# A change to a kernel

A Trainium2 kernel in raw Bass. Each change is traced through the code before it is run; then its result is given, and at the end why.

## The inputs

From the reference program:

~~~python
D_MODEL = 1024
BATCH = 1
SEQ = 512
DEPTH = 2
GRID_W = 64
CTX_LEN = 256
HEAD_DIM = 64
GLA_HEADS = 4
NA_HEADS = 6
SWA_HEADS = 6
SWA_KV_HEADS = 2
GLA_W = GLA_HEADS * HEAD_DIM
NA_W = NA_HEADS * HEAD_DIM
SWA_W = SWA_HEADS * HEAD_DIM
SWA_KV_W = SWA_KV_HEADS * HEAD_DIM
MIX_WIDTH = GLA_W + NA_W + SWA_W
GLA_RANK = 16
GLA_TAU = 16.0
GLA_CHUNK = 64
NA_KH = 8
NA_KW = 16
NA_QW = 16
NA_CB = NA_KW + NA_QW
SWA_WINDOW = 128
SWA_BLOCK = 128
ROPE_THETA = 10000.0
NORM_EPS = 1e-6
D_FF = -(-8 * D_MODEL // (3 * 256)) * 256
IN_SPLITS = (GLA_W, GLA_W, GLA_W, GLA_W, GLA_RANK, GLA_RANK, NA_W, NA_W, NA_W, SWA_W, SWA_KV_W, SWA_KV_W)
IN_WIDTH = sum(IN_SPLITS)
D_MIX = D_MODEL
ATT_HEADS = 8
ATT_HEAD_DIM = 64
ATT_WIDTH = ATT_HEADS * ATT_HEAD_DIM
MLSTM_HEADS = 4
MLSTM_HEAD_DIM = 128
MLSTM_WIDTH = MLSTM_HEADS * MLSTM_HEAD_DIM
Q_RANK = 256
N_IDX_HEADS = 8
IDX_DIM = 64
INDEX_TOPK = 256
Q_BLOCK = 128
MLSTM_CHUNK = 64
CONV_WIDTH = 4
EPS = 1e-6
IN_COLS = sum(IN_SPLITS_2)
def setup_inputs(seed=0):
    out = dict(first_inputs(seed))
    for name, value in second_inputs(seed + 1).items():
        if name != "x":
            out[name + "_2"] = value
    return out
def setup_inputs(seed=0):
    import zlib
    import numpy as np
    out = dict(_drawn_inputs(seed))
    spreads = {}
    factors = {'gla_norm': 3.992,
     'na_rpb': 24.297,
     'swa_sink': 64.0,
     'conv_b_2': 22.198,
     'b_igate_2': 64.0,
     'mlstm_out_norm_2': 4.411,
     'q_latent_norm_2': 5.448,
     'attn_out_norm_2': 5.861,
     'ffn_norm_post_2': 2.776}
    for name, (base, spread) in spreads.items():
        noise = np.random.default_rng([zlib.crc32(name.encode()), seed]).standard_normal(out[name].shape)
        drawn = base * np.exp(spread * noise) if base else spread * noise
        out[name] = jnp.asarray(drawn.astype(out[name].dtype))
    for name, factor in factors.items():
        out[name] = (out[name] * factor).astype(out[name].dtype)
    return out
~~~

## The kernel

This version passes the check below. Parts that the changes do not touch are left out, as marked.

~~~python
from contextlib import ExitStack
import numpy as np
import concourse.bass as bass
from concourse import mybir
F32 = mybir.dt.float32
F32R = mybir.dt.float32r
I32 = mybir.dt.int32
ALU = mybir.AluOpType
ACT = mybir.ActivationFunctionType
AX = mybir.AxisListType.X
PT = 128
D = 1024
# ... lines 13 to 163 left out
def layer(nc, T, w, sems, second, with_ctx, nxt, start_loads=(), following=None, squares=False, gained=None, rescaled=False, store=None):
    X, P, SC, WR, CN, GB, SM = T["X"], T["P"], T["SC"], T["W"], T["C"], T["G"], T["SM"]
    PS, PSA = T["PS"], T["PSA"]
    S = sems
# ... lines 168 to 184 left out
    EX = T["E"]
# ... lines 186 to 235 left out
    mod_units = []
    beside = {}
    def unit(src, k, n, split=True):
        if split:
            split_of.append(len(weight_units))
        slot = slots[len(weight_units) % LAND]
        dst = slot[0:src.shape[0], 0:n] if k == 1 else slot[:, 0:k * n].rearrange("p (k n) -> p k n", n=n)
        weight_units.append((dst, src, (k, n), split))
    def cols(wt, a, n, k0, k1, split=True):
        unit(wt[:, a:a + n].rearrange("(k p) n -> p k n", p=PT)[:, k0:k1], k1 - k0, n, split)
    n_slots = 4 * len(chunks)
    beside_slot = [min(m, n_slots - 1 - (31 - m) // 2) for m in range(32)]
    for j, (a, n, _) in enumerate(chunks):
        for k in range(0, KD, 2):
            cols(w["w_in"], a, n, k, k + 2)
            slot = 4 * j + k // 2
            for m in range(32):
                if start_loads and beside_slot[m] == slot:
                    c, k = 4 + m // 4, 2 * (m % 4)
                    mod_units.append(len(weight_units))
                    unit(w["w_mod"][PT * k:PT * (k + 2), 512 * c:512 * (c + 1)].rearrange("(k p) n -> p k n", p=PT), 2, 512, split=False)
            if second and slot == 8:
                cols(w["w_qidx_up"], 0, 512, 0, 2, split=False)
    if second:
        cols(w["w_q_up"], 0, 512, 0, 2, split=False)
    else:
        bias_units = [len(weight_units) + j for j in range(6)]
        for j in range(6):
            unit(w["bias"][j], 1, UNIT, split=False)
    for j in range(2):
        for k in range(0, KD, 2):
            k = k if second else (k + 2) % KD
            cols(w["w_out"], 512 * j, 512, k, k + 2)
    for m0, m1 in PARTS:
        for m in range(m0, m1):
            for n, a in w["gate_up"]:
                cols(w[n], a + PT * m, PT, 0, KD)
                first_of_two = n == w["gate_up"][0][0] and a == w["gate_up"][0][1]
                beside[len(weight_units) - 1] = []
                if m in (2, 3, 4):
                    beside[len(weight_units) - 1] = [2 * m - 3 if first_of_two else 2 * m - 2]
                elif m and not first_of_two:
                    beside[len(weight_units) - 1] = ([0] if m == 1 else [m + 2] if m > m0 else []) + ([m + 3] if m == m1 - 1 and m + 3 < 24 else [])
        for half in range(2):
            for k, kn in pairs_of(m0, m1):
                cols(w["w_down"], 512 * half, 512, k, kn)
    n_of = {j: s_ for s_, j in enumerate(split_of)}
    early_units = []
    if following:
        n = W_IN2_FIRST if following["second"] else 428
        early_units = [(slots[i][:, 0:2 * n].rearrange("p (k n) -> p k n", n=n),
                        following["w"]["w_in"][:, 0:n].rearrange("(k p) n -> p k n", p=PT)[:, 2 * i:2 * i + 2]) for i in range(LAND)]
    def landed(eng, j):
        n = j // LAND + (1 if start_loads else 0)
        if n:
            eng.wait_ge(S["landed%d" % (j % LAND)], 16 * n)
    def unit_free(sp, j):
        if weight_units[j][3]:
            sp.wait_ge(S["w_low"], n_of[j] + 1)
        else:
            name, n = release[j]
            sp.wait_ge(S[name], n)
    def free_for_norm(B):
        return [(len(B.past) + 4 + i) % 8 for i in range(4)]
    def norm_banks(which, free):
        return Banks([PS[i] for i in free], "turned%d" % which, S, {"d": "normed_low%d" % which})
    def mods_of(m, by):
        if not nxt:
            return []
        if by == "a":
            return [(2 * m - 1, 0, 4)] if m in (1, 2, 3) else [(m + 2, 2, 4)] if m else []
        return [(2 * m, 0, 4)] if m < 3 else [(m + 3, 0, 2)] if m + 3 < 24 else []
    def sums_of(m, by):
        return [i // 2 for i, _, k1 in mods_of(m, "a") if i % 2 and k1 == 4] if by == "d" else []
    def mod_source(w_mod, i):
        return w_mod[512 * (i % 2):512 * (i % 2 + 1), 512 * (i // 2):512 * (i // 2 + 1)].rearrange("(k p) n -> p k n", p=PT)
    def banks():
        return Banks(PS, "filled", S, {"a": "emptied_act", "d": "emptied_dve"})
    def projection_banks():
        return Banks(PS[0:6], "projected", S, {"a": "kept_act", "d": "kept_dve"})
    def out_banks():
        return Banks(PS[0:6], "out_filled", S, {"d": "out_added"})
    def gla_banks():
        return Banks(PS[6:8], "gla_turned", S, {"d": "gla_low"})
    def side_banks():
        return Banks(PS[6:8], "side", S, {"d": "side_added", "a": "side_kept"})
    units = []
    if not second:
        QN = SC[:, 1536:3840].rearrange("p (f n) -> p f n", n=TOK)
        KN = SC[:, 7680:9984].rearrange("p (f n) -> p f n", n=TOK)
        QS = SC[:, 3840:6144].rearrange("p (f n) -> p f n", n=TOK)
        KS = SC[:, 9984:10752]
        SB = [SC[:, a:a + 640] for a in (0, 640, 6144, 6784)]
        PB = [SC[:, a:a + 640] for a in (10752, 11392)] + [EX[:, 640 * i:640 * (i + 1)] for i in range(2)]
        SPREAD = EX[:, 1280:1664]
        MASKS = SC[:, 12288:12288 + M_N]
        SQ = SC[:, 12288:13824]
        RT = [T["E"][:, 768 * i:768 * (i + 1)] for i in range(2)]
        GATHERED = [pr(t, N_V, 384) for t in range(CTX_T, NT)] + [pr(t, G_K, 384) for t in range(CTX_T, NT)]
        for t in range(O0, CTX_T):
            for h in range(NA_H):
                b, f = 64 * (h % 2), h // 2
                units.append(dict(q=QN[b:b + 64, f, t * 128:(t + 1) * 128], at=0, keys=[(0, KN[b:b + 64, f, 0:256])], n=256,
                                  bias=slots[bias_units[0] % LAND][:, 0:256], table=0, sink=None, slot=h, size=6,
                                  v=[pr(s, N_V + 64 * h, 64) for s in range(CTX_T)], y=pr(t, N_Q, 384)))
        for n in range(4):
            v = (0, 1, 1, 2)[n]
            start = min(max(16 * n - 8, 0), 32)
            for h in range(NA_H):
                b, f = 64 * (h % 2), h // 2
                near = KN[b:b + 64, f, 256:768].rearrange("p (r c) -> p r c", c=64)[:, :, start:start + 32]
                zeros = slots[bias_units[2 * v + h // 3] % LAND]
                both = bass.AP(tensor=zeros.tensor, offset=zeros.offset, ap=[list(zeros.ap[0]), [256 * (h % 3 + 1), 2], [1, 256]])
                units.append(dict(q=QN[b:b + 64, f, 256 + 128 * n:384 + 128 * n], at=0, keys=[(0, KN[b:b + 64, f, 0:256]), (256, near)],
                                  n=512, bias=both, table=2 * v + h // 3, sink=None, slot=h, size=6,
                                  v=[pr(s, N_V + 64 * h, 64) for s in range(CTX_T)]
                                  + [GATHERED[2 * n + i][:, 64 * h:64 * h + 64] for i in range(2)], y=pr(CTX_T + n, N_Q, 384)))
        for t in OUT_T:
            for i in range(SWA_H):
                h, b, f = 3 * (i % 2) + i // 2, 64 * (i % 2), i // 2
                u = dict(q=QS[b:b + 64, f, t * 128:(t + 1) * 128], at=256, keys=[(256, KS[b:b + 64, 0:256])], n=256,
                         bias=MASKS[:, 0:256], table=None, sink=h, slot=h, size=6,
                         v=[pr(s, S_V + 64 * (i % 2), 64) for s in range(CTX_T)], y=pr(t, S_Q, 384))
                if t >= CTX_T:
                    lo, hi = max(t - 1, CTX_T), min(t + 2, NT)
                    u["keys"].append((512, KS[b:b + 64, lo * 128:hi * 128]))
                    u["n"] += 128 * (hi - lo)
                    a = M_FIRST if t == CTX_T else M_IN
                    u["bias"] = MASKS[:, a:a + u["n"]]
                    u["v"] += [pr(s, S_V + 64 * (i % 2), 64) for s in range(lo, hi)]
                units.append(u)
        na_groups = 4 + CTX_T - O0
        all_groups = na_groups + len(OUT_T)
        n_of_table = [max(i for i, u in enumerate(units) if u["table"] == j) + 1 for j in range(6)]
    else:
        RT = [X[:, 1280 + 256 * i:1536 + 256 * i] for i in range(2)]
        MK = X[:, 0:1280]
        MKO = [0, 128, 384, 768]
        CQ = SC[:, 8192:9216].rearrange("p (k n) -> p k n", k=2)
        KIT = SC[:, 9216:9728]
        QIT = SC[:, 9728:11264].rearrange("p (t f n) -> p t f n", t=3, n=PT)
        QQI = [SC[:, 12288 + 512 * i:12800 + 512 * i] for i in range(3)]
        RL = QQI + [P[:, 14208:14720]]
        SUMS = [None, SC[:, 11264:11776], X[:, 1280:1664], SC[:, 11264:11776]]
        WK = SC[:, 11776:12288]
        CSN = SC[:, 13824:14080].rearrange("p (t c f) -> p t c f", t=4, c=2)
        ANG = [P[:, 16384 + 128 * i:16512 + 128 * i] for i in range(3)]
        RTP = [P[:, 16024:16280], P[:, 16768:17024]]
        KID = P[:, 13696:14208].rearrange("p (t n) -> p t n", n=128)
        QQ = SC[:, 0:2048].rearrange("p (t n) -> p t n", n=512)
        QTT = SC[:, 2048:4096].rearrange("p (t f n) -> p t f n", t=4, n=PT)
        KTT = SC[:, 4096:6144].rearrange("p (f n) -> p f n", n=512)
        SB = [SC[:, 6144 + 512 * i:6656 + 512 * i] for i in range(4)]
        PB = [SC[:, a:a + 512] for a in (9728, 10240, 10752, 12288)]
        pairs = [(0, 2), (1, 3), (4, 6), (5, 7)]
        ml_units = []
        for n in range(LAT_T):
            for h in range(ATT_H):
                b, f, nk = 64 * (h % 2), h // 2, 128 * (n + 1)
                units.append(dict(q=QTT[b:b + 64, n, f, :], at=0, keys=[(0, KTT[b:b + 64, f, 0:nk])], n=nk,
# ... lines 396 to 467 left out
    with nc.Block() as block:
        @block.tensor
        def _(pe):
            B = banks()
            mine = dict(part=0)
            def warm(n, i=None):
                if i is None:
                    i = len(B.past) % 8
                    B.free(pe, i)
                for _ in range(n):
                    pe.matmul(PS[i], ident, CN[:, C_TRI:C_TRI + 512], start=True, stop=True)
# ... lines 479 to 493 left out
            def product(ah, al, tt, off, n, k0, k1, by, ready=None, B=B, after=None, behind=None, low="emptied_dve", between=None, order=None):
# ... lines 495 to 497 left out
                for k, kn in order:
                    wh, wl = next_unit()
                    for first in range(k, kn) if ready and low and k < 2 else (k,):
# ... lines 501 to 503 left out
                        elif ready:
# ... lines 505 to 608 left out
            if start_loads:
                warm(4)
# ... lines 611 to 613 left out
                warm(3)
# ... lines 615 to 622 left out
                    there[2 + kk] = turn_norm(turned0, IN_T, 2 + kk)
            def turn_beside(slot):
                if not start_loads and slot < 2:
                    for f in (4 + 2 * slot, 5 + 2 * slot):
                        there[f] = turn_norm(turned0, IN_T, f)
            def turn_aside(by, blocks):
                bank = side.fill(pe, by)
                for i, x in enumerate(blocks):
                    mm = pe.transpose(bank[:, i * PT:(i + 1) * PT], x, ident)
                mm.then_inc(S["side"], 1)
            def index_beside(slot):
                if not second:
                    return
                if slot == 6:
                    pe.wait_ge(S["cq"], 1)
                    for k in range(2):
                        turn_aside("d", [pr(t, A_C + 128 * k, 128) for t in IN_T])
                elif slot == 7:
                    pe.wait_ge(S["key_rope"], 1)
                    turn_aside("a", [KID[:, n, :] for n in range(LAT_T)])
                elif slot in (8, 9):
                    if slot == 8:
                        pe.wait_ge(S["side_added"], 2)
                        index_weights.append(next_unit())
                        release.append(("side", side.filled_so_far() + 3))
                    for n in ((1, 2) if slot == 8 else (3,)):
                        bank = side.fill(pe, "a")
                        for k in range(2):
                            mm = pe.matmul(bank[:, :], CQ[:, k, n * PT:(n + 1) * PT], index_weights[0][:, k, :], start=(k == 0), stop=(k == 1))
                        mm.then_inc(S["side"], 1)
                elif slot in (11, 12, 13):
                    n = slot - 10
                    pe.wait_ge(S["index_rope"], n)
                    turn_aside("a", [QQI[n - 1][:, 128 * f:128 * f + 128] for f in range(4)])
                elif slot in (14, 15):
                    pe.wait_ge(S["side_kept"], 9)
                    two = [side.fill(pe, "a") for _ in range(2)]
                    for q in range(2):
                        for p in range(2):
                            h = pairs[2 * (slot - 14) + p][q]
                            b, f = 64 * (h % 2), h // 2
                            mm = pe.matmul(two[p][:, 256 * q:256 * q + 256], QIT[b:b + 64, 0, f, :], KIT[b:b + 64, 0:256], start=True, stop=True)
                            if q:
                                mm.then_inc(S["side"], 1)
                elif 16 <= slot < 24:
                    n = 2 if slot < 20 else 3
                    for h in (2 * (slot % 4), 2 * (slot % 4) + 1):
                        b, f = 64 * (h % 2), h // 2
                        bank = side.fill(pe, "a")
                        pe.matmul(bank[:, 0:128 * (n + 1)], QIT[b:b + 64, n - 1, f, :], KIT[b:b + 64, 0:128 * (n + 1)],
                                  start=True, stop=True).then_inc(S["side"], 1)
            index_weights = []
            PB6, side = projection_banks(), side_banks()
            for j, (a, n, tt) in enumerate(chunks):
                if j == 1 and not start_loads:
                    turned0.all_emptied(pe)
                product(HH, HL, tt, (0, GOFF), n, 0, KD, lambda i: keeps[i % 2], None if j else there, PB6,
                        lambda i: (turn_beside(4 * j + i), mods_beside(4 * j + i), gates_beside(4 * j + i), index_beside(4 * j + i)), None if j else B,
                        "emptied_dve" if start_loads else "normed_low0", None if j else turn_between)
            mods_beside(n_slots)
            PB6.all_emptied(pe)
            B.all_emptied(pe)
            side.all_emptied(pe)
            def softmax_attention():
                def scores(p):
                    if p >= 1:
                        pe.wait_ge(S["mix_max"], 2 * p)
                    a, b = units[2 * p], units[2 * p + 1]
                    for (at, ka), (_, kb) in zip(a["keys"], b["keys"]):
                        cnt = ka.size() // ka.shape[0]
                        pe.matmul(PSA[:, at:at + cnt], a["q"], ka, start=True, stop=True)
                        mm = pe.matmul(PSA[:, 1024 + at:1024 + at + cnt], b["q"], kb, start=True, stop=True)
                    mm.then_inc(S["mix_scores"], 1)
                def turned(i):
                    nb = units[i]["n"] // PT
                    pe.wait_ge(S["mix_exp"], i + 1)
                    if i >= 2:
# ... lines 700 to 706 stand in the diff
                        mm = pe.transpose(dst, SB[i % 4][:, j * PT:(j + 1) * PT], ident)
                    mm.then_inc(S["mix_turn"], 1)
                def values(i):
                    u = units[i]
                    pe.wait_ge(S["mix_turned_dve" if i % 2 == 0 else "mix_turned_act"], i // 2 + 1)
                    if u["n"] > 512:
                        pe.wait_ge(S["mix_fifth"], n_fifth(units, i + 2 - i % 2))
                    g = group_of(units, i)
                    if g and first_of_group(units, i):
                        pe.wait_ge(S["mix_out"], g)
                    out = PS[7][:, 64 * u["slot"]:64 * u["slot"] + 64]
                    for j, v in enumerate(u["v"]):
                        mm = pe.matmul(out, PB[i % 4][:, j * PT:(j + 1) * PT], v, start=(j == 0), stop=(j == len(u["v"]) - 1))
                    mm.then_inc(S["mix_values"], 1)
                spread = [0]
                def values_of_two(p):
                    for i in (2 * p, 2 * p + 1):
                        pe.wait_ge(S["mix_turned_dve" if i % 2 == 0 else "mix_turned_act"], i // 2 + 1)
                    if units[2 * p]["n"] > 512:
                        pe.wait_ge(S["mix_fifth"], n_fifth(units, 2 * p + 2))
                    g = group_of(units, 2 * p)
                    if g and first_of_group(units, 2 * p):
                        pe.wait_ge(S["mix_out"], g)
                    blocks = len(units[2 * p]["v"])
                    for j in range(blocks):
                        for i in (2 * p, 2 * p + 1):
                            h, v = units[i]["slot"], units[i]["v"][j]
                            mm = pe.matmul(PS[7][64 * (h % 2):64 * (h % 2) + 64, 128 * (h // 2):128 * (h // 2) + 128], v,
                                           PB[i % 4][:, j * PT:(j + 1) * PT], start=(j == 0), stop=(j == blocks - 1))
# ... lines 736 to 746 stand in the diff
                warm(2)
                B.all_emptied(pe)
                scores(0)
# ... lines 750 to 757 stand in the diff
                    if p < len(units) // 2:
                        turned(2 * p)
                        turned(2 * p + 1)
                    if p and second:
                        values(2 * p - 2)
                        values(2 * p - 1)
                    elif p:
                        values_of_two(p - 1)
                if second:
                    pe.wait_ge(S["mix_out"], group_of(units, len(units) - 1) + 1)
            def mlstm_attention():
                def tops(h):
                    if h >= 2:
                        pe.wait_ge(S["ml_exp"], 4 * (h - 1))
                        pe.wait_ge(S["ml_masked"], h - 1)
                    pe.matmul(PS[h % 2], CN[0:4, C_SEL + 128 * h:C_SEL + 128 * (h + 1)], TOP[1][:, 256:768],
                              start=True, stop=True).then_inc(S["ml_tops"], 1)
                def scores(g):
                    h, s_ = ml_units[g]
                    if g >= 2:
                        pe.wait_ge(S["ml_prob"], g - 1)
                    pe.matmul(PS[2 + g % 2][:, 0:512 - 128 * s_], QK[:, 4 + h, 128 * s_:128 * (s_ + 1)], QK[:, h, 128 * s_:512],
                              start=True, stop=True).then_inc(S["ml_scores"], 1)
                def values(g):
                    h, n = ml_units[g]
                    pe.wait_ge(S["ml_prob"], g + 1)
                    if h >= 2 and n == 0:
                        pe.wait_ge(S["ml_out"], h - 1)
                    for s_ in range(n + 1):
                        at = ml_at[s_] + 128 * (n - s_)
                        mm = pe.matmul(OUT[h % 2][:, n, 0:129], PTT[h % 2][:, at:at + 128], VA[:, s_, h, :], start=(s_ == 0), stop=(s_ == n))
                    mm.then_inc(S["ml_values"], 1)
                pe.wait_ge(S["conv"], 6)
                warm(4)
                B.all_emptied(pe)
                pe.wait_ge(S["row_tops"], 1)
                pe.wait_ge(S["conv_silu"], 8)
                tops(0)
                scores(0)
                for g, (h, s_) in enumerate(ml_units):
                    if s_ == 0 and h + 1 < ML_H:
                        tops(h + 1)
                    if g + 1 < len(ml_units):
                        scores(g + 1)
                    if g == 0:
                        pe.wait_ge(S["v_ones"], 2)
                    values(g)
                pe.wait_ge(S["ml_out"], ML_H)
            if not second:
                for a, cnt, r in spans(IN_T):
                    bank = B.fill(pe, "d")
                    for i in range(cnt // PT):
                        mm = pe.transpose(bank[0:32, i * PT:(i + 1) * PT], pr(a // PT + i, G_Z, 32), ident)
                    mm.then_inc(S["filled"], 1)
                B.all_emptied(pe)
                pe.wait_ge(S["z_ones"], 1)
                pe.wait_ge(S["z_loaded"], 16 * len(z_loads))
                for t in IN_T:
                    bank = B.fill(pe, turn[t % 2])
                    pe.matmul(bank[:, :], ZT[:, t * PT:(t + 1) * PT], WZ, start=True, stop=True).then_inc(S["filled"], 1)
                for f in range(2):
                    turn_columns(lambda t: pr(t, G_Q + 128 * f, 128), ["d"], OUT_T)
                    turn_columns(lambda t: pr(t, G_K + 128 * f, 128), ["d"])
                if start_loads:
                    mod_columns((6, 7, 8, 9))
                    mod_gates((4, 5, 10, 11), R)
                pe.wait_ge(S["log_decay"], 1)
                for d in (1, 0):
                    for f in range(2):
                        for a, cnt, r in spans(IN_T):
                            bank = B.fill(pe, "a")
                            for i in range(cnt // PT):
                                mm = pe.matmul(bank[:, i * PT:(i + 1) * PT], LA[:, a // PT + i, d * 256 + f * 128:d * 256 + f * 128 + 128],
                                               CN[:, C_TRI + 128 * d:C_TRI + 128 * (d + 1)], start=True, stop=True)
                            mm.then_inc(S["filled"], 1)
                for t in IN_T:
                    bank = B.fill(pe, "a")
# ... lines 835 to 839 left out
                warm(4)
                pe.wait_ge(S["k_end"], 1)
                for d in range(2):
                    for c in range(NCH):
                        par, t, i = c % 2, c // 2, c // 2
                        b = PS[3 * par + (6 * d + i) // 4]
# ... lines 846 to 851 left out
                warm(6, 6)
                pe.wait_ge(S["states"], 1)
                def products(n):
# ... lines 855 to 857 left out
                    for d in range(2):
                        for f in range(2):
                            for hp in range(2):
                                mm = pe.matmul(PS[2 * (n % 2) + hp][:, (d * 2 + f) * 128:(d * 2 + f + 1) * 128],
# ... lines 862 to 865 left out
                for n, t in enumerate(OUT_T):
# ... lines 867 to 870 left out
                    for hp in range(2):
                        for f in range(2):
                            for par in range(2):
                                c = 2 * t + par
                                dirs = [d for d in range(2) if c != first[d]]
                                for d in dirs:
                                    mm = pe.matmul(PS[6 + hp][64 * par:64 * par + 64, 64 * f:64 * f + 64],
# ... lines 878 to 880 left out
                    for h in range(GLA_H):
                        mm = pe.matmul(PS[4 + n % 2][:, 64 * h:64 * h + 64], AM[n % 2][:, h, :], pr(t, G_V + 64 * h, 64), start=True, stop=True)
# ... lines 883 to 901 left out
                def turn_gla():
                    pe.wait_ge(S["mix_out"], all_groups)
# ... lines 904 to 915 left out
                warm(7, 6)
                OB.all_emptied(pe)
            else:
# ... lines 919 to 960 left out
                warm(12)
# ... lines 962 to 971 left out
                warm(11)
# ... lines 973 to 1039 left out
            if following:
                warm(11 if second else 4 if with_ctx else 9)
            assert len(release) == len(weight_units)
        @block.sync
        def _(sp):
# ... lines 1045 to 1055 left out
            for j, (dst, src, _, _) in enumerate(weight_units):
# ... lines 1057 to 1082 left out
                elif not start_loads:
                    continue
                sp.dma_start(dst, src).then_inc(S["landed%d" % (j % LAND)], 16)
                for i in beside.get(j, ()) if nxt else ():
# ... lines 1087 to 1090 left out
                    elif i > 1:
# ... lines 1092 to 1166 left out
        def _(act):
# ... lines 1168 to 1173 left out
            def copy_out(bank, dst):
                act.activation(dst, bank, ACT.Copy).then_inc(S["emptied_act"], 1)
            nroot = [0]
            nsplit = [0]
            def split():
# ... lines 1179 to 1185 left out
                act.activation(WH[s_ % 2][:, 0:k * n], slots[j % LAND][:, 0:k * n], ACT.Copy).then_inc(S["w_high"], 1)
# ... lines 1187 to 1205 left out
            def norm(tt):
# ... lines 1207 to 1212 left out
                for i, t in enumerate(tt):
                    if normed0_by[i] == "a":
                        x = XGV[:, t - CTX_T, :] if rescaled else XV[:, t, :]
                        r = R_X[:, i:i + 1] if squares else rstd[:, i:i + 1]
                        act.activation(XNV[:, t, :], x, ACT.Copy, scale=r).then_inc(S["normed_act0"], 1)
# ... lines 1218 to 1228 left out
            def normed_tile(i, t):
                act.wait_ge(S["inverse1"], normed_by[:i + 1].count("a"))
                act.activation(XNV[:, t, :], XV[:, t, :], ACT.Copy, scale=R_X[:, i:i + 1]).then_inc(S["normed_act1"], 1)
# ... lines 1232 to 1265 left out
            def last_squares(j):
                for i, t in enumerate(OUT_T):
# ... lines 1268 to 1274 left out
                    elif gained is None or not j:
# ... lines 1276 to 1278 left out
                            act.wait_ge(S["x_gained"], i + 1)
                            last_square(XGV[:, i], j, i, SQ2_LEFT)
                        if j:
                            act.activation(R_X[:, i:i + 1], SQ_RIGHT[:, i:i + 1], ACT.Sqrt, scale=1.0 / D,
                                           bias=SQ_BIAS[:, i:i + 1]).then_inc(S["end_root"], 1)
                if not j:
                    left_mean()
            def last_square(src, j, i, to):
                half = slice(512 * j, 512 * (j + 1))
                step(act.activation(SC[:, 512 * i:512 * (i + 1)], src[:, half], ACT.Square, accum_out=to[:, i:i + 1]))
            def gained_roots():
                for i0 in (0, 2):
                    for i in (i0, i0 + 1):
                        act.wait_ge(S["x_last"], LAT_T + i + 1)
                        last_square(XV[:, OUT_T[i]], 1, i, SQ_RIGHT)
                    if i0:
                        act.sem_inc(S["first_squared"], 1)
                    for i in (i0, i0 + 1):
                        act.wait_ge(S["x_gained"], LAT_T + i + 1)
                        last_square(XGV[:, i], 1, i, SQ2_RIGHT)
                act.sem_inc(S["second_squared"], 1)
                act.wait_ge(S["second_mean"], 1)
                act.activation(R_X[:, 0:LAT_T], SQ2_RIGHT, ACT.Sqrt).then_inc(S["end_root"], LAT_T)
            def tile_roots():
                for i, t in enumerate(OUT_T):
                    act.wait_ge(S["x_final"], i + 1)
                    if i < len(OUT_T) - 1:
                        step(act.activation(SC[:, 0:D], XV[:, t, :], ACT.Square, accum_out=SQ_X[:, i:i + 1]))
                    else:
                        act.wait_ge(S["x_squared"], 1)
                    act.activation(R_X[:, i:i + 1], SQ_X[:, i:i + 1], ACT.Sqrt, scale=1.0 / D, bias=eps_col).then_inc(S["end_root"], 1)
            def columns(dst, by, tt=None, scale=1.0, blocks=False):
                for a, cnt, r in spans(tt or IN_T):
                    bank = B.empty(act, by, "a")
                    if bank is not None:
                        src, to = bank[:, 0:cnt], dst(a, cnt)
                        if blocks and cnt == 512:
                            src, to = (src.rearrange("p (r n c) -> p n r c", r=8, n=4), to.rearrange("p (n r c) -> p n r c", r=8, n=4))
                        act.activation(to, src, ACT.Copy, scale=scale).then_inc(S["emptied_act"], 1)
            def softmax_attention():
                def exp(i):
                    u, c = units[i], column_of(units, i)
                    act.wait_ge(S["mix_max"], i + 1)
                    act.activation(SB[i % 4][:, 0:u["n"]], SB[i % 4][:, 0:u["n"]], ACT.Exp, scale=-1.0, bias=NMX[:, c:c + 1],
                                   accum_out=RSM[:, c:c + 1]).then_inc(S["mix_exp"], 1)
                    if u["sink"] is not None and last_of_group(units, i):
                        act.wait_ge(S["mix_sink"], group_of(units, i) + 1 - first_sink)
                        act.activation(SNK[:, 8:14], SNK[:, 8:14], ACT.Exp).then_inc(S["mix_sunk"], 1)
                first_sink = min([group_of(units, i) for i, u in enumerate(units) if u["sink"] is not None] or [0])
                exp(0)
                exp(1)
                for p in range(len(units) // 2):
                    u = units[2 * p + 1]
                    nb = min(u["n"], 512)
                    if 2 * p + 3 < len(units):
                        exp(2 * p + 2)
                    act.wait_ge(S["mix_turn"], 2 * p + 2)
                    if p >= 2:
                        act.wait_ge(S["mix_values"], 2 * p - 2)
                    act.activation(PB[(2 * p + 1) % 4][:, 0:nb], PS[5][:, 0:nb], ACT.Copy).then_inc(S["mix_turned_act"], 1)
                    if u["n"] > 512:
                        for e in range(2):
                            ins = act.activation(PB[(2 * p + e) % 4][:, 512:640], PS[6][:, 128 * e:128 * e + 128], ACT.Copy)
                        ins.then_inc(S["mix_fifth"], 1)
                    if 2 * p + 3 < len(units):
                        exp(2 * p + 3)
                    if not second:
                        if p and first_of_group(units, 2 * p):
                            spread_kept(group_of(units, 2 * p) - 1)
                        for f in blocks_beside(p):
                            act.wait_ge(S["mix_out"], na_groups)
                            turned_high(f)
                        if splits_beside(p):
                            split()
                if not second:
                    spread_kept(all_groups - 1)
            def spread_kept(g):
# ... lines 1356 to 1362 stand in the diff
            def mlstm_attention():
                for g, (h, s_) in enumerate(ml_units):
                    if s_ == 0:
                        act.wait_ge(S["ml_tops"], h + 1)
                        act.wait_ge(S["ml_masked"], h + 1)
                    if g >= 2:
                        act.wait_ge(S["ml_prob"], g - 1)
                    n, key = 512 - 128 * s_, T16[:, s_, h:h + 1]
                    ins = act.activation(DT[g % 2][:, 0:128], MD[h % 2][:, 128 * s_:128 * (s_ + 1)], ACT.Exp, scale=-1.0, bias=key)
                    if n > 128:
                        ins = act.activation(DT[g % 2][:, 128:n], PS[h % 2][:, 128 * (s_ + 1):512], ACT.Exp, scale=-1.0, bias=key)
                    ins.then_inc(S["ml_exp"], 1)
            def silu_rows(at, event, c32=SC32):
                out = c32.rearrange("p k (m r) -> p k m r", r=len(at))
                for r, v in enumerate(at):
                    ins = act.activation(out[:, :, :, r], VT[:, v:v + 8].unsqueeze(2).broadcast_to([PT, KD, 32 // len(at)]), ACT.Silu)
                ins.then_inc(S[event], 1)
            if not start_loads:
                norm(IN_T)
            else:
                act.wait_ge(S["vectors"], 1)
                B.empty(act, "d", "a")
                silu_rows([V_C, V_CC], "silu_c", C_IN)
                for _ in range(8):
                    B.empty(act, "d", "a")
                act.wait_ge(S["x_loaded"], 32)
                norm(IN_T)
            def mod_gates(which, rows):
                for s_ in which:
                    for half in range(2):
                        for r in range(rows):
                            bank = B.empty(act, "a", "a")
                            copy_out(bank[:, :], GBV[:, s_, r, half * 512:(half + 1) * 512])
            if start_loads:
                B.empty(act, "d", "a")
            split()
            turned0 = B if start_loads else norm_banks(0, range(4, 8))
            if not start_loads:
                modulate(0, IN_T, turned0, range(2))
            split()
            modulate(0, IN_T, turned0, range(KD) if start_loads else range(2, 4))
            if rescaled:
                act.activation(R_FIRST, MEAN_SQ, ACT.Sqrt).then_inc(S["first_root"], 1)
            def kept(dst, src, scale=1.0, func=ACT.Copy):
                act.activation(dst, src, func, scale=scale).then_inc(S["side_kept"], 1)
            def relu_beside(n):
                bank, q = side.empty(act, "a", "a"), relus[0]
                relus[0] += 1
                if 4 <= q < 8:
                    act.wait_ge(S["index_sum"], q // 2 - 1)
                elif q >= 8:
                    act.wait_ge(S["pool_sum"], q - 7)
                kept(RL[q % 4][:, 0:n], bank[:, 0:n], 1.0, ACT.Relu)
            relus = [0]
            def index_beside(slot):
                if slot == 4:
                    act.wait_ge(S["angles"], 1)
                    act.activation(CSN[:, :, 1, :], ANG[0].rearrange("p (t f) -> p t f", t=4), ACT.Sin)
                    act.activation(CSN[:, :, 0, :], ANG[1].rearrange("p (t f) -> p t f", t=4), ACT.Sin).then_inc(S["cos_sin"], 1)
                elif slot in (5, 6):
                    if slot == 5:
                        roots(LAT_T)
                    kept(GBV[:, 1, 0, 512 * (slot - 5):512 * (slot - 4)], side.empty(act, "a", "a"))
                elif slot == 7:
                    for _ in range(2):
                        side.empty(act, "d", "a")
                elif slot == 8:
                    kept(KIT, side.empty(act, "a", "a"))
                elif slot in (9, 10):
                    for n in ((1, 2) if slot == 9 else (3,)):
                        kept(QQI[n - 1], side.empty(act, "a", "a"))
                elif slot in (12, 13, 14):
                    kept(QIT[:, slot - 12].rearrange("p f n -> p (f n)"), side.empty(act, "a", "a"))
                elif 15 <= slot < 25:
                    for _ in range(2):
                        relu_beside(512 if slot < 17 else 384 if slot < 21 else 512)
            PB6, side = projection_banks(), side_banks()
            for j, (a, n, tt) in enumerate(chunks):
                for i in range(4 if j < len(chunks) - 1 else 3):
# ... lines 1442 to 1448 left out
                    elif not start_loads and j in (2, 3) and i < 2 and g < 2 * R:
                        bank = side.empty(act, "a", "a")
                        act.activation(GBV[:, 1, g % R, g // R * 512:g // R * 512 + 512], bank, ACT.Copy).then_inc(S["side_kept"], 1)
                for i, t in enumerate(tt):
                    bank = PB6.empty(act, keeps[i % 2], "a")
                    if bank is not None:
                        act.activation(pr(t, a, n), bank[:, 0:n], ACT.Copy).then_inc(S["kept_act"], 1)
            if not second:
# ... lines 1457 to 1494 left out
                act.wait_ge(S["mix_out"], all_groups)
# ... lines 1496 to 1501 left out
                for f in range(2):
                    for a, cnt, r in spans(OUT_T):
                        act.activation(HH[:, f, a - GOFF:a - GOFF + cnt], TG.share(act)[:, 0:cnt], ACT.Copy).then_inc(S["h_high"], 1)
                split()
            else:
# ... lines 1507 to 1510 left out
                for n in range(LAT_T):
                    bank = B.empty(act, "a", "a")
                    act.activation(QTT[:, n].rearrange("p f n -> p (f n)"), bank[:, :], ACT.Copy, scale=0.125).then_inc(S["emptied_act"], 1)
# ... lines 1514 to 1523 left out
                for f in range(8):
# ... lines 1525 to 1529 left out
                    act.activation(CP[f % 2][:, 3:515], bank[:, :], ACT.Copy)
                    cw, cb = VT[:, V_CWT + f:V_CWT + f + 1], VT[:, V_CB + f:V_CB + f + 1]
                    act.activation(QK[:, f, 0:3], cb.broadcast_to([PT, 3]), ACT.Copy)
# ... lines 1533 to 1543 left out
                for f in range(KD):
                    for a, cnt, r in spans(OUT_T):
                        act.activation(HH[:, f, a - GOFF:a - GOFF + cnt], B.share(act)[:, 0:cnt], ACT.Copy).then_inc(S["h_high"], 1)
# ... lines 1547 to 1587 left out
            elif second and store is None:
                tile_roots()
        @block.vector
        def _(dve):
# ... lines 1592 to 1696 left out
            def softmax_attention():
# ... lines 1698 to 1729 left out
                def output(i):
                    size, g = units[i]["size"], group_of(units, i)
                    y = units[i]["y"]
                    if second:
# ... lines 1734 to 1736 left out
                        dve.tensor_tensor(y, PS[7][:, 0:64 * size].rearrange("p (h d) -> p h d", d=64),
                                          RCP[:, 0:size].unsqueeze(2).broadcast_to([PT, size, 64]), ALU.mult).then_inc(S["mix_out"], 1)
                    else:
                        dve.wait_ge(S["mix_values"], i + size)
                        dve.wait_ge(S["mix_spread_kept"], g + 1)
                        dve.tensor_tensor(y, PS[7][:, 0:384], SPREAD, ALU.mult).then_inc(S["mix_out"], 1)
# ... lines 1743 to 1745 left out
                for p in range(len(units) // 2):
# ... lines 1747 to 1754 left out
                    nb = min(units[2 * p]["n"], 512)
# ... lines 1756 to 1758 left out
                    dve.tensor_copy(PB[2 * p % 4][:, 0:nb], PS[4][:, 0:nb]).then_inc(S["mix_turned_dve"], 1)
# ... lines 1760 to 1767 left out
            def mlstm_attention():
                def masked(h):
# ... lines 1770 to 1772 left out
                    dve.tensor_tensor(MD[h % 2].rearrange("p (s q) -> p s q", s=4), PS[h % 2].rearrange("p (s q) -> p s q", s=4),
                                      CN[:, C_LATE:C_LATE + 128].unsqueeze(1).broadcast_to([PT, 4, PT]), ALU.add).then_inc(S["ml_masked"], 1)
                def prob(g):
# ... lines 1776 to 1781 left out
                    dve.scalar_tensor_tensor(PTT[h % 2][:, ml_at[s_]:ml_at[s_] + n], PS[2 + g % 2][:, 0:n], float(np.float32(128 ** -0.5)),
# ... lines 1783 to 1907 left out
            def beside_projection(j, i):
# ... lines 1909 to 1917 left out
                elif slot == 4:
# ... lines 1919 to 1925 left out
                elif slot == 5:
# ... lines 1927 to 1933 left out
                elif slot == 6:
# ... lines 1935 to 1939 left out
                elif slot == 7:
# ... lines 1941 to 1944 left out
                elif slot in (10, 11, 12):
# ... lines 1946 to 1951 left out
                elif slot == 13:
                    for _ in range(3):
                        side.skip("a")
                elif slot in (15, 16):
# ... lines 1956 to 1967 left out
                elif 17 <= slot < 21:
                    choose(1, 4 * (slot - 17), 4 * (slot - 16))
                elif slot == 21:
                    dve.tensor_copy(MK[:, 0:128], CN[:, C_CAU:C_CAU + 128])
                    mask(1)
                elif 22 <= slot < 27:
# ... lines 1974 to 1992 left out
            for j, (a, n, tt) in enumerate(chunks):
                for i in range(4):
# ... lines 1995 to 2004 left out
                    elif j == 3 and i in (1, 2):
# ... lines 2006 to 2021 left out
            if not second:
# ... lines 2023 to 2064 left out
                for k in range(NCH - 1):
                    for d in range(2):
                        c, after = order[d][k], order[d][k + 1]
                        i = c // 2
                        sums = PS[3 * (c % 2) + (6 * d + i) // 4][:, ((6 * d + i) % 4) * 128:((6 * d + i) % 4 + 1) * 128]
# ... lines 2070 to 2077 left out
                def masked(n):
# ... lines 2079 to 2081 left out
                    for d, to in enumerate((AM[n % 2], AB[n % 2])):
                        tri = CN[:, C_TRI + 128 * d:C_TRI + 128 * (d + 1)].unsqueeze(1).broadcast_to([PT, 2, PT])
                        for hp in range(2):
                            b4 = PS[2 * (n % 2) + hp].rearrange("p (d f n) -> p d f n", d=2, f=2)
# ... lines 2086 to 2089 left out
                for n, t in enumerate(OUT_T):
# ... lines 2091 to 2094 left out
                    step(dve.tensor_copy(y, PS[4 + n % 2][:, 0:256]))
                    y4 = y.rearrange("p (f q e) -> p f q e", f=2, q=2)
                    for hp in range(2):
                        ins = dve.tensor_tensor(y4[:, :, hp, :], y4[:, :, hp, :], PS[6 + hp][:, 0:128].rearrange("p (f e) -> p f e", f=2), ALU.add)
# ... lines 2099 to 2182 left out
            def add_gated(which, B, t, half, last):
# ... lines 2184 to 2193 left out
                elif last:
# ... lines 2195 to 2346 left out
def n_fifth(units, i):
    return sum(u["n"] > 512 for u in units[1:i:2])
# ... lines 2349 to 2376 left out
def program(nc, a, out):
    with ExitStack() as stack:
# ... lines 2379 to 2381 left out
        T = dict(X=sb("x_res", NT * D))
# ... lines 2383 to 2385 left out
        T.update(W=sb("weights", LAND * UNIT), weights_high=sb("weights_high", 2 * UNIT, F32R),
                 weights_low=sb("weights_low", 2 * UNIT, F32R), C=sb("constants", C_N), G=sb("gates", 4 * D),
                 SM=sb("small", 928), PI=sb("positions_sb", 4, I32), E=sb("extra", E_N))
# ... lines 2389 to 2392 left out
        T["PSA"] = stack.enter_context(nc.psum_tensor("banks", [PT, 4096], F32))[:, :]
        T["PS"] = [T["PSA"][:, 512 * i:512 * (i + 1)] for i in range(8)]
        S = Semaphores(nc, stack)
# ... lines 2396 to 2460 left out
~~~

## The check

Each version is built for the chip and then run in the instruction-level simulator with its race detector on. The run must end, and the outputs must be finite and agree with the reference within bounds. A version can fail by a data race, a semaphore race, a deadlock, NaN or inf, wrong values, a read of memory that it has not written, or a refusal by the build. The simulator fills memory that was never written with NaN and refuses most reads of bytes that still belong to an earlier tile.

## Change 1, to the kernel above

~~~diff
--- before.py
+++ after.py
@@ -700,7 +700,7 @@
                         pe.wait_ge(S["mix_turned_dve" if i % 2 == 0 else "mix_turned_act"], i // 2)
                         if n_fifth(units, i):
                             pe.wait_ge(S["mix_fifth"], n_fifth(units, i))
-                    if nb > 4 and spread[0]:
+                    if i % 2 == 0 and spread[0]:
                         pe.wait_ge(S["mix_spread_kept"], spread[0])
                     for j in range(nb):
                         dst = PS[4 + i % 2][:, j * PT:(j + 1) * PT] if j < 4 else PS[6][:, (i % 2) * PT:(i % 2 + 1) * PT]
@@ -736,11 +736,10 @@
                     mm.then_inc(S["mix_values"], 2)
                     if last_of_group(units, 2 * p + 1):
                         pe.wait_ge(S["mix_inverse"], g + 1)
-                        if n_fifth(units, 2 * p + 4):
-                            pe.wait_ge(S["mix_fifth"], n_fifth(units, 2 * p + 4))
+                        pe.wait_ge(S["mix_turned_dve"], min(p + 2, len(units) // 2))
                         for f in range(3):
                             for q in range(2):
-                                mm = pe.matmul(PS[6][64 * q:64 * q + 64, 128 * f:128 * f + 128],
+                                mm = pe.matmul(PS[4][64 * q:64 * q + 64, 128 * f:128 * f + 128],
                                                RCP[:, 2 * f + q:2 * f + q + 1].broadcast_to([PT, 64]), ident, start=True, stop=True)
                         mm.then_inc(S["mix_spread"], 1)
                         spread[0] += 1
@@ -750,8 +749,6 @@
                 if second:
                     pe.wait_ge(S["nearly_chosen"], 1)
                     warm(5, 6)
-                else:
-                    warm(3, 6)
                 for p in range(len(units) // 2 + 1):
                     if p + 1 < len(units) // 2:
                         scores(p + 1)
@@ -1356,7 +1353,7 @@
                 act.wait_ge(S["mix_spread"], g + 1)
                 if g:
                     act.wait_ge(S["mix_out"], g)
-                act.activation(SPREAD, PS[6][:, 0:384], ACT.Copy).then_inc(S["mix_spread_kept"], 1)
+                act.activation(SPREAD, PS[4][:, 0:384], ACT.Copy).then_inc(S["mix_spread_kept"], 1)
             def turned_high(f):
                 for x, high, _ in turned_parts(f):
                     act.activation(high, x, ACT.Copy).then_inc(S["h_high"], 1)
~~~

### Trace

1. Hunks in order.
   - In `turned(i)` the wait on `mix_spread_kept` changes its condition from `nb > 4` to `i % 2 == 0`.
   - In `values_of_two(p)` the wait on `mix_fifth` becomes `mix_turned_dve >= min(p + 2, len(units) // 2)`, and the six spread matmuls write `PS[4]` instead of `PS[6]`.
   - `warm(3, 6)` goes for the first layer kind.
   - ACT's `spread_kept` reads `PS[4][:, 0:384]`.

2. Who else uses `PS[4]` in this phase? Scores write `PSA[:, at...]` and `PSA[:, 1024 + at...]` with at most 640 columns, so banks 0 to 3. Even units turn into `PS[4 + i % 2]`, which is `PS[4]`; odd ones use `PS[5]`; the fifth block uses `PS[6]`; values use `PS[7]`. DVE reads `PS[4]` through `tensor_copy(PB[2 * p % 4]..., PS[4]...)`. The new spread therefore shares its bank only with even turns and their DVE copy.

3. Does the spread overwrite a turn not yet copied? PE trip p runs `scores(p+1)`, `turned(2p)`, `turned(2p+1)`, `values_of_two(p-1)`. Groups have three pairs.
   - The first group ends at pair 2, so its spread comes in trip 3, after `turned(6)` wrote `PS[4]`. The wait is min(2+2, N) = 4, that is, the copies for pairs 0 to 3. The copy of unit 6 is the fourth.
   - A middle group ending at pair 5 waits for 7, after `turned(12)`, whose copy is the seventh.
   - The last has p = N-1 with nothing turned after it: min(N+1, N) = N, and all N copies exist.

   DVE increments once per pair, on the copy itself, so the wait is exact.

4. Does a later turn overwrite a spread ACT has not read? After the first spread, `spread[0]` is 1. The next even turn, `turned(8)`, waits `mix_spread_kept >= 1`, and that increment rides on ACT's copy. `turned(9)` follows on the same queue. Every even turn waits, whatever nb is. DVE's next read of `PS[4]` follows `mix_turn` from those transposes, so no two engines meet in bank 4 inside the loop.

5. Can the new waits close a cycle? In PE trip 3 the wait needs DVE's copy for pair 3, which needs `turned(6)`, already issued. ACT reaches `spread_kept(0)` in its trip 3 after `exp(8)` and `exp(9)`, `mix_turn >= 8` and `mix_values >= 4`; all come from PE work ahead of the spread and from DVE maxima for `scores(4)`, also ahead. A cycle would need DVE to call `output` of group 0, which waits `mix_spread_kept >= 1`, before its copy for pair 3. The calls of `output` are in left-out lines. ACT calls `spread_kept` after its own turn copy, so the matching DVE placement would be after the copy. No cycle appears in the printed lines.

6. Is `PS[6]` left unguarded? The spread no longer touches it. Fifth-block reuse still waits `mix_fifth >= n_fifth(units, i)` in `turned`, and `values_of_two` waits `mix_fifth` before reading `PB`. The removed wait guarded only the spread's write to `PS[6]`.

7. Removing `warm(3, 6)`: it carries no increment or wait when given a bank. All later writers of bank 6 here are complete transposes, so no reader needs its data.

8. Legality and coverage: the spread's f and q loops write columns 0 to 383 on partitions 0 to 127, the whole of what ACT reads. Each matmul has `start=True`. The Trainium skill's PSUM page says `first_mm` clears written bits of the bank and quadrants but not data; no sum is open in `PS[4]`, so nothing is lost.

9. What uses `PS[4]` after the last spread? `out_banks` covers `PS[0:6]`, and the output product reads k from 2 first. `turn_gla` waits `mix_out >= all_groups`; DVE's last `output` waits `mix_spread_kept`, so anything behind that wait is ordered after ACT's read. If the product fills bank 4 before it, on blocks 2 and 3 only, ACT's last read could be unordered. The order of the calls and the DVE low-part increments are in left-out lines, so this stays open and unproven.

10. Weighing: inside the loop the bank handover is exact in both directions, with first, middle and last counts agreeing. The riskiest new access is the spread's write into `PS[4]`, closed by `pe.wait_ge(S["mix_turned_dve"], min(p + 2, len(units) // 2))`. A bank race at the tail comes next in likelihood, then a cycle through DVE's `output`. The forecast is a pass, with that tail as the main doubt.

Verdict before the run: it passes the check (chance of passing: 66 in 100).

### Result

The version failed with a data race.

~~~text
PsumBankConflict: PSUM bank conflict (core 0): PE WRITE(banks) and the earlier Activation READ(banks) both use PSUM bank 4, partitions 0-31, and nothing orders them: the earlier instruction is Activation instruction #276 and engine PE is only synchronized with Activation instructions through #275.
Prior Instruction I-7733 : ACT Activation wait:S[mix_out]>=11 out=[dt.float32@extra_set+1280:[[4552, 128], [1, 384]]] in=[dt.float32@banks_set+2048:[[4096, 128], [1, 384]], 0, 1, 0] func=ActivationFunctionType.Copy  update:S[mix_spread_kept]++1
Current Instruction I-3040 :  PE Matmult out=[dt.float32@banks_set+2048:[[4096, 128], [1, 512]]] in=[dt.float32r@weights_high_set:[[2048, 128], [1, 512]], dt.float32r@h_high_1_49_set+2048:[[6144, 128], [1, 128]]] start_tensor_calc=True stop_tensor_calc=False tile_size=(128, 128) tile_position=(0, 0) 
~~~

## Trying a fix

Step 9 left this fault open. Activation instruction #276, waiting `mix_out` >= 11, is the last `spread_kept`, reading bank 4; PE's 512-column Matmult starts the output product there. The attention must end with PE waiting for all `spread[0]` counts of `mix_spread_kept`.

~~~diff
--- before.py
+++ after.py
@@ -763,4 +763,6 @@
                 if second:
                     pe.wait_ge(S["mix_out"], group_of(units, len(units) - 1) + 1)
+                else:
+                    pe.wait_ge(S["mix_spread_kept"], spread[0])
             def mlstm_attention():
                 def tops(h):
~~~

PE queue order puts every later write of bank 4 behind the last ACT copy, whose increment brings `mix_spread_kept` to `spread[0]`. The last spread is already issued, and ACT needs only attention work. The message shows PE already synchronized through #275, so a cycle through a split that needs the product is unlikely. A left-out DVE step that waits on the product before output 10, or a second bank conflict hidden behind this one, remains the risk. Chance of passing: 87 in 100.

The patched version passed the check.

The run confirms that the added wait orders the last ACT copy before PE's bank 4 write; it was not run on a chip. The patch cures the fault, but the wait can also hold later PE work that does not write bank 4. The attention need not end with it: a wait anywhere before the next bank 4 write, likely in left-out lines, would give the same order. That the write belongs to the output product is inferred, since that code is left out; the message fits it, for the `h_high` offset of 2048 is block 2 (2 * 768 + 512), the block with which `(k + 2) % KD` starts. "ACT needs only attention work" is false: its loop also calls `split()` and `turned_high(f)`.

## Why change 1 failed

The Trainium skill's PSUM page decides the case: a TensorE write and a ScalarE read in one bank and quadrant must be kept apart, or they can collide, return wrong data and raise the collision error, depending on timing. Before the change every spread used `PS[6]`, outside the `PS[0:6]` of `out_banks`. Earlier spreads in `PS[4]` are closed by the next even `turned(i)`; after the last one no `turned` follows.

The trace in hindsight. Step 9 reached the right place, then left it open: "If the product fills bank 4 before it, on blocks 2 and 3 only, ACT's last read could be unordered." Step 10 still forecast a pass.

The printed code carried the suspicion further. Step 4 showed that an even `turned` protects each earlier spread, and step 3 noted that the last has "nothing turned after it". The exit wait on `mix_out` stood under `if second:` alone. The printed call of `turned_high` waits for `mix_out >= na_groups`, so some h blocks can be ready before the last group's output. The order `(k + 2) % KD` puts blocks 0 and 1 at the end of the product, and `turn_gla` waits for `mix_out >= all_groups`. Together these point to a product that likely starts without waiting for the last spread's copy.

The counts in step 3 hold on a recount.

To carry over. When a PSUM buffer moves to another bank, check its last use against the next phase's bank set: a guard placed in the next loop trip does not cover the final trip.
